# A change to a kernel

A Trainium2 kernel in Tile. Each change is traced through the code before it is run; then its result is given, and at the end why.

## The inputs

From the reference program:

~~~python
D_MODEL = 2048
BATCH = 1
SEQ = 512
DEPTH = 1
DEC_BATCH = 8
DEC_SEQ = 4
PAST_LEN = 4096
PAGE_SIZE = 128
MIX_WIDTH = D_MODEL
ATTN_WIDTH = MIX_WIDTH // 2
POOL_WIDTH = MIX_WIDTH - ATTN_WIDTH
HEAD_DIM = 64
N_HEADS_A = ATTN_WIDTH // HEAD_DIM
DILATED_CONFIGS = ((128, 1), (512, 4), (2048, 16))
MAX_WINDOW = max(w for w, _ in DILATED_CONFIGS)
BLOCK = 128
POOL_WINDOWS = (2, 4, 8, 16)
N_POOL_GROUPS = len(POOL_WINDOWS)
POOL_GROUP_DIM = POOL_WIDTH // N_POOL_GROUPS
POOL_STATE = max(POOL_WINDOWS) - 1
NUM_BUCKETS = 32
MAX_DISTANCE = MAX_WINDOW
D_FF = -(-8 * D_MODEL // (3 * 256)) * 256
IN_COLS = 3 * ATTN_WIDTH + POOL_WIDTH
EPS = 1e-6
kernel_name = "hymba_dilated_pool_decoder_step"
_drawn_inputs = setup_inputs
def setup_inputs(seed: int = 0) -> dict:
    key = jax.random.key(seed)
    ks = jax.random.split(key, 16)
    win_cache = min(MAX_WINDOW, PAST_LEN)
    nrm = jax.random.normal
    f32 = jnp.float32
    return {
        "x_prompt": nrm(ks[0], (BATCH, SEQ, D_MODEL), f32),
        "x_sample": nrm(ks[1], (DEC_BATCH, DEC_SEQ, D_MODEL), f32),
        "cache_k": nrm(ks[2], (DEPTH, DEC_BATCH, win_cache, N_HEADS_A, HEAD_DIM), f32),
        "cache_v": nrm(ks[3], (DEPTH, DEC_BATCH, win_cache, N_HEADS_A, HEAD_DIM), f32),
        "state_pool": nrm(ks[4], (DEPTH, DEC_BATCH, POOL_STATE, POOL_WIDTH), f32),
        "rel_bias": 0.5 * nrm(ks[5], (NUM_BUCKETS, N_HEADS_A), f32),
        "norm_mix": 1.0 + 0.05 * nrm(ks[6], (DEPTH, D_MODEL), f32),
        "w_in": nrm(ks[7], (DEPTH, D_MODEL, IN_COLS), f32) * D_MODEL ** -0.5,
        "w_pool": nrm(ks[8], (DEPTH, N_POOL_GROUPS, POOL_GROUP_DIM, POOL_GROUP_DIM), f32) * POOL_GROUP_DIM ** -0.5,
        "pool_scale": 1.0 + 0.05 * nrm(ks[9], (DEPTH, POOL_WIDTH), f32),
        "w_out": nrm(ks[10], (DEPTH, MIX_WIDTH, D_MODEL), f32) * MIX_WIDTH ** -0.5,
        "norm_ffn": 1.0 + 0.05 * nrm(ks[11], (DEPTH, D_MODEL), f32),
        "w_gate": nrm(ks[12], (DEPTH, D_MODEL, D_FF), f32) * D_MODEL ** -0.5,
        "w_up": nrm(ks[13], (DEPTH, D_MODEL, D_FF), f32) * D_MODEL ** -0.5,
        "w_down": nrm(ks[14], (DEPTH, D_FF, D_MODEL), f32) * D_FF ** -0.5,
        "norm_final": 1.0 + 0.05 * nrm(ks[15], (D_MODEL,), f32),
    }
def setup_inputs(seed=0):
    import zlib
    import numpy as np
    out = dict(_drawn_inputs(seed))
    spreads = {}
    factors = {}
    for name, (base, spread) in spreads.items():
        noise = np.random.default_rng([zlib.crc32(name.encode()), seed]).standard_normal(out[name].shape)
        drawn = base * np.exp(spread * noise) if base else spread * noise
        out[name] = __import__('jax').numpy.asarray(drawn.astype(out[name].dtype))
    for name, factor in factors.items():
        out[name] = (out[name] * factor).astype(out[name].dtype)
    return out
~~~

## The kernel

This version passes the check below. Parts that the changes do not touch are left out, as marked.

~~~python
import math
from collections import deque
from contextlib import ExitStack
import numpy as np
import concourse.bass as bass
import concourse.tile as tile
from concourse import mybir
F32 = mybir.dt.float32
F32R = mybir.dt.float32r
AF = mybir.ActivationFunctionType
ALU = mybir.AluOpType
AX = mybir.AxisListType
PSUM = bass.MemoryType.PSUM
DRAM = bass.MemoryType.DRAM
P = 128
DM = 2048
KT = DM // P
SEQ = 512
DB, DT = 8, 4
NS = DB * DT
TOK = SEQ + NS
HALF = TOK // 2
H, DH = 16, 64
FF = 5632
NFF = FF // P
NB = 32
WC = 2048
EPS = 1e-6
NEG = -1.0e30
CONFIGS = ((128, 1), (512, 4), (2048, 16))
POOL_W = (2, 4, 8, 16)
PST = 15
KEYS = [i for i in range(WC - 512) if i % 16 < DT] + list(range(WC - 512, WC))
NK = len(KEYS)
NJ = NK // P
NL = NK + NS
HL = NL // 2
NK1 = HL - NS
PIECE = 2048
U_ORDER = [6, 7, 4, 5, 2, 3, 0, 1]
CHUNK = 12
F_ORDER = list(range(12)) + list(range(22, 34)) + list(range(12, 21)) + list(range(34, 37)) + [21] + list(range(37, 44))
def bucket(d):
    if d < NB // 2:
        return max(d, 0)
    v = np.log(np.float32(d) / np.float32(NB // 2)) / np.float32(math.log(WC / (NB // 2))) * np.float32(NB // 2)
    return min(NB // 2 + int(v), NB - 1)
def mult(d):
    return sum(1 for w, s in CONFIGS if 0 <= d <= w and d % s == 0)
def split12(x):
    m, e = np.frexp(np.float64(x))
    hi = np.ldexp(np.round(m * 4096) / 4096, e)
    return np.float32(hi), np.float32(np.float64(x) - hi)
def constants():
    c = {}
# ... lines 56 to 94 left out
    c["ident"] = np.eye(P, dtype=np.float32)
    return c
class Stream:
    def __init__(self, nc, pool, units, width, ahead_dma, ahead_prep, held):
        self.nc, self.pool, self.units, self.width = nc, pool, units, width
        self.ahead_dma, self.ahead_prep, self.held = ahead_dma, ahead_prep, held
        self.nd = self.nh = self.np = self.nu = 0
        self.lead = 1
        self.raw, self.parts = {}, {}
    def load(self, upto):
        while self.nd < min(len(self.units), upto):
            ap = self.units[self.nd]
            t = self.pool.tile([P, self.width, P], F32, tag="raw", name="raw", bufs=self.ahead_dma)
            self.nc.sync.dma_start(t[:, :ap.shape[1]], ap)
            self.raw[self.nd] = (t, ap.shape[1])
            self.nd += 1
    def prep(self, upto):
        nc = self.nc
        bufs = self.ahead_prep + self.held + 1
        upto = min(len(self.units), upto)
        while self.np < upto:
            while self.nh < min(len(self.units), self.np + 1 + self.lead):
                self.load(self.nh + 1)
                t, n = self.raw.pop(self.nh)
                hi = self.pool.tile([P, self.width, P], F32R, tag="whi", name="whi", bufs=bufs)
                nc.scalar.activation(hi[:, :n], t[:, :n], AF.Copy)
                self.parts[self.nh] = (t, hi, n)
                self.nh += 1
            t, hi, n = self.parts[self.np]
            lo = self.pool.tile([P, self.width, P], F32R, tag="wlo", name="wlo", bufs=bufs - 1)
            nc.vector.tensor_sub(lo[:, :n], t[:, :n], hi[:, :n].bitcast(F32))
            self.parts[self.np] = (hi, lo, n)
            self.np += 1
    def next(self):
        self.prep(self.nu + 1 + self.ahead_prep)
        self.load(self.np + self.ahead_dma)
        return self.take()
    def take(self):
        r = self.parts.pop(self.nu)
        self.nu += 1
        return r
def program(ctx, tc, a):
    nc = tc.nc
    ctx.enter_context(tc.manual_schedule())
    def pool(name, side="left", **k):
        return tc.tile_pool(name=name, bufs=1, side=side, **k)
    cst = ctx.enter_context(pool("cst"))
    dr = ctx.enter_context(tc.tile_pool(name="dr", bufs=1, space=DRAM))
    pacc = ctx.enter_context(tc.tile_pool(name="pacc", bufs=1, space=PSUM))
    dma = nc.sync.dma_start
    gains = cst.tile([P, 3, KT], F32, name="gains")
    nc.scalar.dma_start(gains, a["gains"])
    ident = cst.tile([P, P], F32, name="ident")
    nc.scalar.dma_start(ident, a["ident"])
    ones = cst.tile([P, 1], F32, name="ones")
    nc.gpsimd.memset(ones, 1.0 / DM)
    fd = dr.tile([H, 640], F32, name="fd")
    mixd = [dr.tile([P, TOK], F32, name=f"mixd{i}") for i in range(KT)]
    x1d = [dr.tile([P, TOK], F32, name=f"x1d{i}") for i in range(KT)]
    def two(t):
        return t.rearrange("p (a b) -> p a b", a=2)
    def acc_tile():
        return pacc.tile([P, 2, 512], F32, tag="acc", name="acc", bufs=2)
    def mm3(acc, wh, wl, xh, xl, i, kt, start, stop):
        for h in range(2):
            c = slice(h * HALF, (h + 1) * HALF)
            o = acc[:, h, :HALF]
            nc.tensor.matmul(o, wh[:, i, :], xh[:, kt, c], start=start, stop=False)
            nc.tensor.matmul(o, wh[:, i, :], xl[:, kt, c], start=False, stop=False)
            nc.tensor.matmul(o, wl[:, i, :], xh[:, kt, c], start=False, stop=stop)
    eps = cst.tile([P, 1], F32, name="eps")
    nc.gpsimd.memset(eps, EPS)
    first = cst.tile([P, 1], F32, name="first")
    nc.scalar.activation(first, eps, AF.Copy)
    def inv_rms_steps(pool, ssum, banks, out=None):
        n = ssum.shape[1]
        full = n // P
        cols = [k * P for k in range(full)] + ([n - P] if n % P else [])
        m = banks[0][:, :len(cols)]
        for k, c in enumerate(cols):
            nc.tensor.matmul(m[:, k:k + 1], ssum[:, c:c + P], ones[:, :1], start=True, stop=True)
        yield
        v, s, r = (pool.tile([P, len(cols)], F32, name=x, tag=x) for x in ("rv", "rs", "rr"))
        nc.scalar.activation(s, m, AF.Sqrt, bias=eps)
        nc.vector.tensor_scalar(v, m, EPS, None, op0=ALU.add)
        nc.vector.reciprocal(r, s)
        nc.vector.tensor_mul(s, r, r)
        nc.vector.scalar_tensor_tensor(s, s, -0.5, v, op0=ALU.mult, op1=ALU.mult)
        nc.vector.scalar_tensor_tensor(r, s, 1.5, r, op0=ALU.add, op1=ALU.mult)
        yield
        yield
        for k, c in enumerate(cols):
            f = k * P
            w = min(P, n - f)
            o = banks[1][:, f:f + w] if f + w <= 512 else banks[0][:, :w]
            nc.tensor.matmul(o, r[:, k:k + 1].to_broadcast([P, P]), ident[:, f - c:f - c + w], start=True, stop=True)
        yield
        if out is not None:
            nc.vector.tensor_copy(out[:, :512], banks[1])
            nc.vector.tensor_copy(out[:, 512:], banks[0][:, :n - 512])
    def inv_rms(*args):
        for _ in inv_rms_steps(*args):
            pass
    UW = 4
    NU = KT // UW
# ... lines 200 to 218 left out
    hH = hp_.tile([P, KT, TOK], F32R, name="hH")
    hL = hp_.tile([P, KT, TOK], F32R, name="hL")
    rinv = hp_.tile([P, TOK], F32, name="rinv")
    ep = pa.enter_context(pool("ep"))
    psx = ExitStack()
    pS = psx.enter_context(tc.tile_pool(name="pS", bufs=1, space=PSUM))
    qT, kT, vT, spl = {}, {}, {}, {}
    def q_out(hp, acc):
        qT[hp] = ep.tile([P, TOK], F32, name="qT", tag="tA")
        nc.vector.scalar_tensor_tensor(two(qT[hp]), acc[:, :, :HALF], DH ** -0.5, two(rinv), op0=ALU.mult, op1=ALU.mult)
    def k_out(hp, acc):
        kT[hp] = ep.tile([P, TOK], F32, name="kT", tag="tB")
        nc.vector.tensor_mul(two(kT[hp]), acc[:, :, :HALF], two(rinv))
        dma(a["k"][hp], kT[hp])
    def project(acc):
        for u in range(NU):
            wh, wl, _ = ws.next()
            for i in range(UW):
                kt = UW * u + i
                mm3(acc, wh, wl, hH, hL, i, kt, kt == 0, kt == KT - 1)
                yield
    accq, acck = acc_tile(), acc_tile()
    with pool("st", side="right") as sp:
        rb33 = sp.tile([NB + 1, H], F32, name="rb33")
        nc.gpsimd.memset(rb33, 1.0)
        nc.scalar.dma_start(rb33[:NB], a["rel_bias"])
        c33 = sp.tile([NB + 1, 640], F32, name="c33")
        nc.scalar.dma_start(c33, a["c33"])
        f_sb = ep.tile([H, 640], F32, name="f_sb", tag="pm")
        ssum = sp.tile([P, TOK], F32, name="ssum")
        xts = [None] * KT
        def load_x(lo, hi):
            for kt in range(lo, hi):
                xts[kt] = sp.tile([P, TOK], F32, name="xt", tag="xt", bufs=KT)
                dma(xts[kt], a["xT"][kt])
        def norm_step(kt):
            x = xts[kt]
            gcol = gains[:, 0, kt:kt + 1]
            nc.scalar.activation(hH[:, kt, :], x, AF.Copy, scale=gcol)
            nc.vector.scalar_tensor_tensor(hL[:, kt, :], x, gcol, hH[:, kt, :].bitcast(F32), op0=ALU.mult,
                                           op1=ALU.subtract)
        def square_step(kt):
            if kt == 0:
                nc.scalar.activation(ssum, xts[kt], AF.Square)
            else:
                sq = sp.tile([P, TOK], F32, name="sq", tag="sq", bufs=2)
                nc.scalar.activation(sq, xts[kt], AF.Square)
                nc.vector.tensor_add(ssum, ssum, sq)
        load_x(0, 1)
        ws.load(2)
        load_x(1, 4)
        ws.load(4)
        load_x(4, 8)
        ws.lead = 0
        norm_step(0)
        ws.prep(2)
        norm_step(1)
        ws.load(6)
        load_x(8, 12)
        for u in range(NU):
            wq, wk = ws.take(), ws.take()
            for i in range(UW):
# ... lines 281 to 285 left out
                if i >= 2:
                    ws.prep(2 * u + 1 + i)
                    ws.load(2 * u + 5 + i)
                if kt == 3:
                    load_x(12, KT)
                for acc, w in ((accq, wq), (acck, wk)):
                    mm3(acc, w[0], w[1], hH, hL, i, kt, kt == 0, kt == KT - 1)
                if kt == 8:
                    fps = pS.tile([P, 512], F32, tag="S", name="fps")
# ... lines 295 to 302 left out
        accv = pS.tile([P, 2, 512], F32, tag="samp", name="accv")
        racc = [pS.tile([P, 512], F32, tag=t, name="racc") for t in "ST"]
        rms = inv_rms_steps(sp, ssum, racc, rinv)
        for i, _ in enumerate(project(accv)):
            if i < 8:
                square_step(8 + i)
# ... lines 309 to 315 left out
    at = ra.enter_context(pool("at", side="right"))
# ... lines 317 to 323 left out
    NBUF = 3
    loaded = deque()
    state = {"n": 0}
    rb4 = at.tile([P, H], F32, name="rb4")
    delta = at.tile([P, DT], F32, name="delta")
    bohR = at.tile([P, NL], F32R, name="bohR")
    browR = at.tile([16, NL], F32R, name="browR")
    selR = at.tile([16, P], F32R, name="selR")
    vmask = at.tile([P, 4, P], F32, name="vmask")
    sel64 = at.tile([P, 64], F32, name="sel64")
    btH = at.tile([P, 4, P], F32R, name="btH")
    btL = at.tile([P, 4, P], F32R, name="btL")
    qz = [at.tile([P, 2, 160], F32, name=f"qz{i}") for i in range(4)]
    qd = [at.tile([P, 2, 32], F32, name=f"qd{i}") for i in range(4)]
    kn = [at.tile([P, NS], F32, name=f"kn{i}") for i in range(4)]
    vn = [at.tile([P, P], F32, name=f"vn{i}") for i in range(4)]
    pt7 = at.tile([P, P], F32, name="pt7")
    rbH = at.tile([P, H], F32R, name="rbH")
    rbL = at.tile([P, H], F32R, name="rbL")
    kvp = [ra.enter_context(pool("kvp", side="right"))]
    def load_piece():
        n = state["n"]
        if n < len(pieces) and len(loaded) < NBUF:
            src = pieces[n]
            t = kvp[0].tile([P, PIECE], F32, tag="kv", name="kv", bufs=NBUF)
            w = src.shape[1] * src.shape[2]
            v = t[:, :w].rearrange("p (c k) -> p c k", c=src.shape[1])
            dma(v, src)
            loaded.append(v)
            state["n"] = n + 1
    for t in qz + qd + vn + [pt7]:
        nc.gpsimd.memset(t, 0.0)
    def setup_steps():
        for t in range(DT):
            dma(rb4[t * NB:(t + 1) * NB], a["rel_bias"])
        dma(delta, a["delta"])
        stage = kvp[0].tile([P, PIECE], F32, tag="kv", name="kv", bufs=NBUF)
# ... lines 361 to 386 left out
    def v_out(hp, acc):
        vT[hp] = at.tile([P, TOK], F32, name="vT", tag="vT", bufs=2)
        nc.vector.tensor_mul(two(vT[hp]), acc[:, :, :HALF], two(rinv))
        dma(a["v"][hp], vT[hp])
    ths = {}
    def bias_load(hp):
        ths[hp] = []
        for s in range(2):
            t = at.tile([P, SEQ], F32, name="th", tag=f"th{s}")
            dma(t, bass.AP(tensor=fd.tensor, offset=fd.offset + (2 * hp + s) * 640, ap=[[1, P], [1, SEQ]]))
            ths[hp].append(t)
    bias_load(0)
    def spread(hp):
        q, k = qT.pop(hp), kT.pop(hp)
        p = hp % 4
        for hl in range(2):
            r = slice(64 * hl, 64 * hl + 64)
            qs = q[r, SEQ:].rearrange("p (h b t) -> p h b t", h=2, b=4)
            z = qz[p][r].rearrange("p h (b c) -> p h b c", b=4)[:, :, :, 4 * hl:4 * hl + 4]
            nc.vector.tensor_copy(z, qs)
            d = qd[p][r].rearrange("p h (b c) -> p h b c", b=4)[:, :, :, 4 * hl:4 * hl + 4]
            nc.vector.tensor_copy(d, qs)
        nc.vector.tensor_copy(kn[p], k[:, SEQ:])
        spl[hp] = q, k
    def prompt_steps(hp):
        v = vT.pop(hp)
        qk = spl.pop(hp)
        qh, kh, ql, kl = (at.tile([P, SEQ], F32R, name=n, tag=n) for n in ("qh", "kh", "ql", "kl"))
        tiles4 = lambda t: t.rearrange("p (a b) -> p a b", a=4)
# ... lines 416 to 421 left out
        nc.vector.tensor_sub(kl, qk[1][:, :SEQ], kh.bitcast(F32))
        th = ths.pop(hp)
        pt = pS.tile([P, 4, P], F32, tag="S", name="tps")
        for j in range(4):
            nc.tensor.transpose(pt[:, j], v[:, j * P:(j + 1) * P], ident)
        vtok = at.tile([P, 4, P], F32, name="vtok", tag="vtok")
        nc.vector.tensor_copy(vtok, pt)
        yield
        pt = pS.tile([P, 4, P], F32, tag="T", name="tps")
# ... lines 431 to 433 left out
        ptt = [at.tile([P, 3, SEQ], F32, name="ptt", tag=f"ptt{s}") for s in range(2)]
        probs, sms = {}, {}
        def scores(i):
            w = (i + 1) * P
            c = slice(i * P, (i + 1) * P)
            ps = [pS.tile([P, 512], F32, tag=t, name="S") for t in "ST"]
            for k, (q, x) in enumerate(((qh, kh), (qh, kl), (ql, kh))):
                for s in range(2):
                    r = slice(64 * s, 64 * s + 64)
                    nc.tensor.matmul(ps[s][:, :w], q[r, c], x[r, :w], start=(k == 0), stop=(k == 2))
            for s in range(2):
                prob = at.tile([P, SEQ], F32, name="prob", tag="prob", bufs=4)
                sm = at.tile([P, 4], F32, name="sm", tag="sm", bufs=4)
                nc.vector.tensor_tensor_reduce(prob[:, :w], ps[s][:, :w], th[s][:, SEQ - w:], 1.0, NEG, op0=ALU.add,
                                               op1=ALU.max, accum_out=sm[:, 0:1])
                nc.vector.tensor_scalar(sm[:, 1:2], sm[:, 0:1], -1.0, None, op0=ALU.mult)
                nc.scalar.activation(prob[:, :w], prob[:, :w], AF.Exp, bias=sm[:, 1:2], accum_out=sm[:, 2:3])
                probs[2 * i + s], sms[2 * i + s] = prob, sm
        def scaled(n):
            w = (n // 2 + 1) * P
            sm = sms.pop(n)
            nc.vector.reciprocal(sm[:, 3:4], sm[:, 2:3])
            nc.vector.tensor_scalar(probs[n][:, :w], probs[n][:, :w], sm[:, 3:4], None, op0=ALU.mult)
        def turned(n):
            i, s = divmod(n, 2)
            prob = probs.pop(n)
            pt = pS.tile([P, 4, P], F32, tag="ST"[s], name="tps")
            for j in range(i + 1):
                nc.tensor.transpose(pt[:, j], prob[:, j * P:(j + 1) * P], ident)
            m = min(i + 1, 3)
            nc.vector.tensor_copy(ptt[s][:, :m, i * P:(i + 1) * P], pt[:, :m])
            if i == 3:
                nc.scalar.activation(ptt[s][:, 1, :P], pt[:, 3], AF.Copy)
# ... lines 467 to 481 left out
        po = pS.tile([P, 512], F32, tag="S", name="O")
# ... lines 483 to 489 left out
        m = at.tile([P, SEQ], F32, name="mp", tag="mp")
# ... lines 491 to 493 left out
    def sample_steps(g):
        ps = pS.tile([P, 2, 512], F32, tag="samp", name="SS")
# ... lines 496 to 516 left out
        sm = at.tile([P, 4], F32, name="sm", tag="sms", bufs=2)
        prob = at.tile([P, NL], F32, name="sprob", tag="sprob")
# ... lines 519 to 529 left out
        ptr = at.tile([P, NJ, P], F32, name="ptr", tag="ptr")
        for half in range(2):
            pt = pS.tile([P, 4, P], F32, tag="T", name="tps")
# ... lines 533 to 544 left out
        pot = pS.tile([P, 2, 512], F32, tag="samp", name="SO")
# ... lines 546 to 559 left out
        vm = at.tile([P, 4, P], F32, name="vm", tag="vm")
# ... lines 561 to 566 left out
        m = at.tile([P, 64], F32, name="ms", tag="ms")
# ... lines 568 to 572 left out
    PAD = 16
    psc = ep.tile([P, 8], F32, name="psc")
    rcnt = ep.tile([P, 16], F32, name="rcnt")
    sts = {}
    def state_load(ft):
        sts[ft] = ep.tile([P, DB, PST], F32, name="st", tag="st")
        dma(sts[ft], a["state"][:, ft])
    def u_out(ft, acc):
        g, w = ft // 2, POOL_W[ft // 2]
        st = sts.pop(ft)
        u = ep.tile([P, PAD + TOK], F32, name="u", tag="tA")
        nc.gpsimd.memset(u[:, :PAD], 0.0)
        nc.vector.tensor_mul(two(u[:, PAD:]), acc[:, :, :HALF], two(rinv))
        dma(a["pp"][ft], u[:, PAD + SEQ - PST:PAD + SEQ])
        yield
        uc = ep.tile([P, DB, PST + DT], F32, name="uc", tag="uc")
        nc.vector.tensor_copy(uc[:, :, :PST], st)
        nc.vector.tensor_copy(uc[:, :, PST:], u[:, PAD + SEQ:].rearrange("p (b t) -> p b t", b=DB))
        n = u_order.index(ft) + 1
        if n < len(u_order):
            state_load(u_order[n])
        dma(a["sp"][ft], uc[:, :, DT:])
        yield
        z = ep.tile([P, TOK], F32, name="z", tag="tB")
        cur, sh, lvl = u, 1, 0
        while sh < w:
            lo = PAD - (w - 2 * sh)
            nxt = ep.tile([P, PAD + SEQ], F32, name="ps", tag=f"ps{lvl % 2}")
# ... lines 601 to 609 left out
        while sh < w:
            lo = PST - (w - 2 * sh)
            nxt = ep.tile([P, DB, PST + DT], F32, name="ss", tag=f"ss{lvl % 2}")
# ... lines 613 to 617 left out
        if ft % 2 == 0:
            zH[g] = ep.tile([P, 2, TOK], F32R, name="zH", tag="zH")
            zL[g] = ep.tile([P, 2, TOK], F32R, name="zL", tag="zL")
# ... lines 621 to 623 left out
    def pool_load(g):
        wpp[g] = ep.tile([P, 2, 256], F32, name="wpr", tag="wpr")
        dma(wpp[g], a["w_pool"][:, g])
    def pool_weights(g):
        raw = wpp[g]
        wH = ep.tile([P, 2, 256], F32R, name="wpH", tag="wpH")
        wL = ep.tile([P, 2, 256], F32R, name="wpL", tag="wpL")
        nc.scalar.activation(wH, raw, AF.Copy)
        nc.vector.tensor_sub(wL, raw, wH.bitcast(F32))
        wpp[g] = (wH, wL)
    def pool_out(g, psum, done):
        wH, wL = wpp.pop(g)
        for _ in range(2):
            yield
        for n in range(2):
            m = ep.tile([P, TOK], F32, name="pm", tag="pm")
            for h in range(2):
                o = psum[0].tile([P, 512], F32, tag="ST"[h] if psum[1] == 1 else "T", name="pout", bufs=psum[1])[:, :HALF]
# ... lines 642 to 650 left out
                yield
    def run(gen, n=10 ** 6):
        r = 0
        for _ in range(n):
            r = next(gen, -1)
            if r == -1:
                return -1
        return r or 0
    def finish(queue):
        while queue:
            run(queue.pop())
    SPAN = 3 * KT
    S_FROM, S_TO = 2 * SPAN, 28 * KT
    S_STEPS, P_STEPS = 4 * 16, 36
# ... lines 665 to 668 left out
    def tick(lo, hi):
        clock["d"] += 1
        d = clock["d"]
        if d < S_FROM and d % 3 == 0:
            run(setup, 1)
        if d == S_FROM:
            run(setup)
        while prompt and clock["p"] < (d - lo) * P_STEPS / (hi - lo):
            clock["p"] += 1
            if run(prompt[0], 1) < 0:
                prompt.pop()
        while samples and clock["s"] < (d - S_FROM) * S_STEPS / (S_TO - S_FROM):
            r = run(samples[0], 1)
            if r < 0:
                samples.popleft()
            elif r == 0:
                break
            clock["s"] += 1
    for hp in range(8):
        for out in (q_out, k_out, v_out):
            acc = accv
            if hp:
                acc = acc_tile()
                for _ in project(acc):
                    tick(SPAN * hp, SPAN * hp + SPAN - 2)
            if hp or out is v_out:
                out(hp, acc)
        finish(prompt)
        clock["p"] = 0
        spread(hp)
        prompt.append(prompt_steps(hp))
        if hp % 2:
            samples.append(sample_steps(hp // 2))
    pool_load(u_order[0] // 2)
    state_load(u_order[0])
    dma(psc, a["pool_scale"])
    dma(rcnt, a["rcnt"])
    def to_dram(kt, m):
        dma(mixd[kt], m)
    def mix_in(kt, t):
        nc.scalar.activation(mH[:, kt], t, AF.Copy)
        nc.vector.tensor_sub(mL[:, kt], t, mH[:, kt].bitcast(F32))
    staged = deque()
    def mix_load():
        if mixes:
            kt = mixes.popleft()
            t = mx.tile([P, TOK], F32, name="mst", tag="mt", bufs=5)
            dma(t, mixd[kt])
            staged.append((kt, t))
    pb = ExitStack()
    ctx_b = ctx.enter_context(ExitStack())
    mixes = deque()
    pools = deque()
    pp = [pS, 1]
    for n, ft in enumerate(u_order):
        if n == 6:
            finish(prompt)
            while samples:
                run(samples.popleft())
            ra.close()
            psx.close()
            mx = ctx_b.enter_context(pool("mx", side="right"))
            mp = pb.enter_context(pool("mp", side="right"))
            mH = mp.tile([P, KT, TOK], F32R, name="mH")
            mL = mp.tile([P, KT, TOK], F32R, name="mL")
            pp[:] = [pb.enter_context(tc.tile_pool(name="pw", bufs=1, space=PSUM)), 2]
            mixes.extend(list(range(8)) + [8 + f for f in u_order[:4]])
            for _ in range(4):
                mix_load()
        acc = acc_tile()
        for i, _ in enumerate(project(acc)):
            tick(8 * SPAN, 8 * SPAN + 3 * KT)
            if pools and run(pools[0], 1) < 0:
                pools.popleft()
            if staged and i % 2 and (n > 6 or i > 5):
                mix_in(*staged.popleft())
                mix_load()
        if n % 2 == 0:
            pool_weights(ft // 2)
        elif n < 7:
            pool_load(u_order[n + 1] // 2)
        pools.append(u_out(ft, acc))
        run(pools[0], 1)
        if n % 2:
            pools.append(pool_out(ft // 2, pp, to_dram if n < 4 else mix_in))
    m_order = list(range(8)) + [8 + f for f in u_order]
    HK = KT // 2
    B11, B21, T2, T1, T3, T4 = range(6)
    bH = bL = None
    HF = NFF // 2
    class Winograd:
        P1, P2, P6, P5, P7, P4, P3 = range(7)
        ORDER = (P2, P6, P5, P7, P1, P4, P3)
        def __init__(self, pairs, raw, ops, sums, out):
            self.pairs, self.raw, self.ops, self.sums, self.out = pairs, raw, ops, sums, out
            seq = [(0, self.P1)]
            for i in range(len(pairs)):
                for p in self.ORDER:
                    seq.append((i + 1, p) if p == self.P1 else (i, p))
            self.seq = [x for x in seq if x[0] < len(pairs)]
            self.np = self.nh = self.nl = 0
            self.q, self.s, self.parts, self.bank, self.cp = {}, {}, {}, {}, {}
            self.later = deque()
        def load(self, upto):
            while self.nl < min(upto, len(self.pairs)):
                i = self.nl
                for what in ("a11", "a12", "s1", "s3", "a22"):
                    for u in range(2):
                        self.load_unit(i, what, u)
                self.nl += 1
        def load_unit(self, i, what, u):
            if (i, what, u) in self.q:
                return
            pool, tag, bufs = self.raw[{(0, "a12"): "a11", (1, "a11"): "a12"}.get((i, what), what)]
            t = pool.tile([P, UW, P], F32, name=what, tag=tag, bufs=bufs)
            w, n0, n1 = self.pairs[i]
            def part(r, c):
                k = (HK if c == 2 else 0) + UW * u
                return w[n1 if r == 2 else n0][:, k:k + UW, :]
            terms = {"a11": ((1, 1),), "a12": ((1, 2),), "a22": ((2, 2),), "s1": ((2, 1), (2, 2)),
                     "s3": ((2, 1), (1, 1))}[what]
            dma(t, part(*terms[0]))
            for x in terms[1:]:
                nc.gpsimd.dma_start(t, part(*x), accum_op=ALU.add)
            self.q[i, what, u] = t
        def prep(self, upto):
            upto = min(upto, 2 * len(self.seq))
            while self.np < upto:
                while self.nh < min(2 * len(self.seq), self.np + 2) and self.ready(self.nh):
                    self.high()
                x, hi = self.parts[self.np]
                lo = wpa.tile([P, UW, P], F32R, tag="wlo", name="wlo", bufs=4)
                nc.vector.tensor_sub(lo, x, hi.bitcast(F32))
                self.parts[self.np] = (hi, lo)
                self.np += 1
        def ready(self, n):
            (i, p), u = self.seq[n // 2], n % 2
            return p in (self.P1, self.P2) or i < self.nl
        def high(self):
            if True:
                (i, p), u = self.seq[self.nh // 2], self.nh % 2
                r = lambda what: self.q[i, what, u]
                new = lambda tag: self.sums.tile([P, UW, P], F32, name=tag, tag=tag, bufs=2)
                if p == self.P1:
                    x = r("a11")
                elif p == self.P2:
                    x = r("a12")
                elif p == self.P6:
                    x = self.s[i, u] = new("s2")
                    nc.vector.tensor_add(x, r("s1"), self.q.pop((i, "a11", u)))
                elif p == self.P5:
                    x = self.q.pop((i, "s1", u))
                elif p == self.P7:
                    x = self.q.pop((i, "s3", u))
                elif p == self.P4:
                    x = self.q.pop((i, "a22", u))
                else:
                    x = new("s4")
                    nc.vector.tensor_add(x, self.q.pop((i, "a12", u)), self.s.pop((i, u)))
                hi = wpa.tile([P, UW, P], F32R, tag="whi", name="whi", bufs=5)
                nc.scalar.activation(hi, x, AF.Copy)
                self.parts[self.nh] = (x, hi)
                self.nh += 1
        def run(self, between=None):
            for n, (i, p) in enumerate(self.seq):
                if p == self.P1:
                    self.load(i + 2)
                name = {self.P2: "Y", self.P5: "Z", self.P3: "Z"}.get(p, "X")
                start = p in (self.P1, self.P2, self.P5)
                if start:
                    self.bank[i, name] = pC.tile([P, 512], F32, name=name, tag=name, bufs=2 if name == "X" else 1)
                o = self.bank[i, name][:, :HALF]
                bh, bl = self.ops(p)
                for u in range(2):
                    self.prep(2 * n + u + 3)
                    ahead = self.nh - 1
                    if self.later and self.seq[ahead // 2][1] not in (self.P6, self.P7, self.P3):
                        self.later.popleft()()
                    wh, wl = self.parts.pop(2 * n + u)
                    for j in range(UW):
                        k = UW * u + j
                        first, last = start and k == 0, k == HK - 1
                        nc.tensor.matmul(o, wh[:, j], bh[:, k], start=first, stop=False, skip_group_check=True)
                        nc.tensor.matmul(o, wh[:, j], bl[:, k], start=False, stop=False, skip_group_check=True)
                        nc.tensor.matmul(o, wl[:, j], bh[:, k], start=False, stop=last, skip_group_check=True)
                if between:
                    between(n)
                self.out(self, i, p, o)
    fc = ExitStack()
    pC = None
    gd = [dr.tile([P, 2, TOK], F32, name=f"gd{i}") for i in range(HF)]
    pairs = [(a[w], p, p + HF) for p in range(HF) for w in ("w_gate", "w_up")]
    raws = {"a11": (wpa, "raw", 4)}
    ops = {}
    cur = {}
    def ff_out(wn, i, p, o):
        if p == wn.P1:
            cur[i] = (fp if i % 4 == 0 else mx).tile([P, 2, TOK], F32, name="gu", tag="h" if i % 2 == 0 else "t")
        r = cur[i]
        c = lambda x, y: r[:, x, y * HALF:(y + 1) * HALF]
        if p in (wn.P1, wn.P6, wn.P7):
            t = fp.tile([P, HALF], F32, name="cp", tag=f"cp{p}")
            nc.scalar.activation(t, o, AF.Copy)
            wn.cp[i, p] = t
        if p == wn.P2:
            nc.vector.tensor_add(c(0, 0), o, wn.cp.pop((i, wn.P1)))
        elif p == wn.P7:
            nc.vector.scalar_tensor_tensor(c(1, 1), wn.bank[i, "Z"][:, :HALF], -1.0, wn.cp.pop((i, wn.P7)),
                                           op0=ALU.mult, op1=ALU.subtract)
        elif p == wn.P4:
            nc.scalar.activation(c(1, 0), o, AF.Copy, scale=-1.0)
        elif p == wn.P3:
            nc.vector.tensor_add(c(0, 1), o, wn.cp.pop((i, wn.P6)))
            for n in range(2):
                wn.later.append(lambda n=n: nc.vector.tensor_mul(r[:, n], r[:, n], rinv2))
            if i % 2 == 0:
                wn.later.append(lambda: nc.scalar.activation(r, r, AF.Silu))
            else:
                g = cur.pop(i - 1)
                del cur[i]
                for n in range(2):
                    wn.later.append(lambda n=n: nc.vector.tensor_mul(g[:, n], g[:, n], r[:, n]))
                wn.later.append(lambda: dma(gd[i // 2], g))
    xs = {}
    nts = [nt for i in range(HK) for nt in (i, i + HK)]
    def load_x2(n):
        if n < KT:
            xs[n] = mx.tile([P, TOK], F32, name="xr", tag="mt", bufs=5)
            dma(xs[n], a["xT"][nts[n]])
    later = deque()
    def flush(n=10 ** 6):
        while later and n:
            later.popleft()()
            n -= 1
    wn = Winograd(pairs, raws, lambda p: ops[p], None, ff_out)
    load_x2(0)
    for n, nt in enumerate(nts):
        load_x2(n + 1)
        acc = acc_tile()
        for u in range(NU):
            wh, wl, _ = ws.next()
            flush(3)
            if n == KT - 1 and u == 0:
                for w in ("a11", "a12"):
                    wn.load_unit(0, w, 0)
                    wn.load_unit(0, w, 1)
            if n == KT - 1 and u == NU - 1:
                wn.prep(2)
            for i in range(UW):
                j = UW * u + i
                if pools and run(pools[0], 1) < 0:
                    pools.popleft()
                mm3(acc, wh, wl, mH, mL, i, m_order[j], j == 0, j == KT - 1)
        if bH is None:
            assert not pools
            pa.close()
            bp = ctx_b.enter_context(pool("bp"))
            bH = [bp.tile([P, HK, HALF], F32R, name=f"bH{i}", tag=f"bH{i}") for i in range(6)]
            bL = [bp.tile([P, HK, HALF], F32R, name=f"bL{i}", tag=f"bL{i}") for i in range(6)]
            rinv2 = bp.tile([P, TOK], F32, name="rinv2")
            ssum2 = bp.tile([P, TOK], F32, name="ssum2")
        if n == KT - 1:
            wn.prep(3)
        x1 = mx.tile([P, TOK], F32, name="x1", tag="mt", bufs=5)
        nc.vector.tensor_add(two(x1), acc[:, :, :HALF], two(xs.pop(n)))
        dma(x1d[nt], x1)
        if n % 2 == 0:
            h = mx.tile([P, 2, TOK], F32, name="h", tag="h")
        later.append(lambda n=n, nt=nt, h=h, x1=x1:
                     nc.scalar.activation(h[:, n % 2], x1, AF.Copy, scale=gains[:, 1, nt:nt + 1]))
        def square(n=n, x1=x1):
            if n == 0:
                nc.scalar.activation(ssum2, x1, AF.Square)
            else:
                sq = mx.tile([P, TOK], F32, name="sq2", tag="mt", bufs=5)
                nc.scalar.activation(sq, x1, AF.Square)
                later.append(lambda: nc.vector.tensor_add(ssum2, ssum2, sq))
        later.append(square)
        if n % 2:
            t = mx.tile([P, 4, HALF], F32, name="t", tag="t")
            q = lambda i, j, h=h: h[:, i, j * HALF:(j + 1) * HALF]
            subs = [(q(0, 0), 1.0, q(0, 1)), (q(1, 1), -1.0, t[:, 0]), (q(1, 1), 1.0, q(0, 1)), (q(1, 0), -1.0, t[:, 1])]
            xs6 = [q(0, 0), q(1, 0), t[:, 1], t[:, 0], t[:, 2], t[:, 3]]
            k = n // 2
            high = lambda b, k=k, x=xs6: nc.scalar.activation(bH[b][:, k], x[b], AF.Copy)
            low = lambda b, k=k, x=xs6: nc.vector.tensor_sub(bL[b][:, k], x[b], bH[b][:, k].bitcast(F32))
            sub = lambda i, s=subs, t=t: nc.vector.scalar_tensor_tensor(t[:, i], *s[i], op0=ALU.mult, op1=ALU.subtract)
            todo = [(high, B11), (high, B21), (sub, 0), (sub, 1), (low, B11), (low, B21), (high, T2), (high, T1),
                    (low, T2), (low, T1), (sub, 2), (sub, 3), (high, T3), (high, T4), (low, T3), (low, T4)]
            later.extend([lambda f=f, x=x: f(x) for f, x in todo])
    flush(8)
    wn.prep(4)
    flush(3)
    pb.close()
    fp = fc.enter_context(pool("fp", side="right"))
    pC = fc.enter_context(tc.tile_pool(name="pC", bufs=1, space=PSUM))
    for w in ("a12", "s1", "s3", "a22"):
        raws[w] = (fp, w, 4)
    wn.sums = fp
    wn.load(1)
    b22H = fp.tile([P, HK, HALF], F32R, name="b22H")
    b22L = fp.tile([P, HK, HALF], F32R, name="b22L")
    for p, n in ((wn.P1, B11), (wn.P2, B21), (wn.P6, T2), (wn.P5, T1), (wn.P7, T3), (wn.P4, T4)):
        ops[p] = (bH[n], bL[n])
    ops[wn.P3] = (b22H, b22L)
    b22 = {}
    rms = deque()
    def between(n):
        if n in (1, 2):
            flush(5)
        if n == 3:
            racc = acc_tile()
            rms.append(inv_rms_steps(fp, ssum2, (racc[:, 0], racc[:, 1]), rinv2))
        if rms and run(rms[0], 1) < 0:
            rms.popleft()
        if 1 <= n < 5:
            for k in (2 * n - 2, 2 * n - 1):
                b22[k] = mx.tile([P, HALF], F32, name="b22", tag="mt", bufs=5)
                dma(b22[k], x1d[HK + k][:, HALF:])
        if 3 <= n < 7:
            for k in (2 * n - 6, 2 * n - 5):
                gcol = gains[:, 1, HK + k:HK + k + 1]
                nc.scalar.activation(b22H[:, k], b22[k], AF.Copy, scale=gcol)
                nc.vector.scalar_tensor_tensor(b22L[:, k], b22[k], gcol, b22H[:, k].bitcast(F32), op0=ALU.mult,
                                               op1=ALU.subtract)
    ws2 = Stream(nc, wpa, [a["w_down"][nt][:, k:k + UW, :] for c, n in chunks[:-1] for nt in range(KT)
                           for k in range(c, c + n, UW)], UW, 4, 2, 2)
    parts = {}
    def load_g(ci):
        c0, n = chunks[ci]
        groups, staged = [], deque()
        parts[ci] = groups
        def split():
            f, t, (gH, gL) = staged.popleft()
            nc.scalar.activation(gH[:, f], t, AF.Copy)
            return lambda: nc.vector.tensor_sub(gL[:, f], t, gH[:, f].bitcast(F32))
        low = None
        for f in range(n):
            if f % UW == 0:
                b = 3 * (ci % 2) + f // UW
                groups.append(tuple(bp.tile([P, UW, TOK], F32R, name=f"g{x}{b}", tag=f"b{x}{b}") for x in "HL"))
            t = mx.tile([P, TOK], F32, name="gst", tag="mt", bufs=5)
            ff = F_ORDER[c0 + f]
            dma(t, gd[ff % HF][:, ff // HF])
            staged.append((f % UW, t, groups[-1]))
            if low:
                low()
                low = None
            if len(staged) > 2:
                low = split()
            yield
        while low or staged:
            if low:
                low()
            low = split() if staged else None
            yield
    g0 = load_g(0)
    N1 = len(wn.seq)
    def between1(n):
        between(n)
        if n == N1 - 2:
            ws2.load(4)
        if n >= N1 - 8:
            run(g0, 1)
    wn.run(between1)
    ws2.prep(2)
    fc.close()
    fq = ctx.enter_context(pool("fq", side="right"))
    pac2 = ctx.enter_context(tc.tile_pool(name="pac2", bufs=1, space=PSUM))
    x2 = fq.tile([P, KT, TOK], F32, name="x2")
    ssum3 = fq.tile([P, TOK], F32, name="ssum3")
    flip = [0]
    def acc4():
        flip[0] ^= 1
        if flip[0]:
            return pac2.tile([P, 2, 512], F32, tag="acc2", name="acc2", bufs=2)
        return acc_tile()
    lastw, lastr = {}, {}
    def last_load(nt):
        if nt < KT:
            lastr[nt] = wpa.tile([P, UW, P], F32, tag="raw", name="raw", bufs=4)
            dma(lastr[nt], a["w_down"][nt][:, chunks[-1][0]:, :])
    def last_high(nt):
        if nt < KT:
            if nt % 4 == 0:
                b = (1, 2, 4, 5)[nt // 4]
                lastw[nt // 4] = [bp.tile([P, 17, P], F32R, name=f"w{x}{b}", tag=f"b{x}{b}") for x in "HL"]
            nc.scalar.activation(lastw[nt // 4][0][:, nt % 4 * UW:(nt % 4 + 1) * UW], lastr[nt], AF.Copy)
    def last_low(nt):
        if nt < KT:
            h, l = (x[:, nt % 4 * UW:(nt % 4 + 1) * UW] for x in lastw[nt // 4])
            nc.vector.tensor_sub(l, lastr.pop(nt), h.bitcast(F32))
    for ci, (c0, n) in enumerate(chunks[:-1]):
        groups = parts.pop(ci)
        ahead = load_g(ci + 1)
        for nt in range(KT):
            if ci == 0:
                dma(x2[:, nt], x1d[nt])
            acc = acc4()
            for u in range(n // UW):
                if ci == nt == 0:
                    run(g0, 10 ** 6 if u == n // UW - 1 else 2)
                wh, wl, _ = ws2.next()
                gH, gL = groups[u]
                for i in range(UW):
                    k = UW * u + i
                    mm3(acc, wh, wl, gH, gL, i, i, k == 0, k == n - 1)
            if nt > 0:
                run(ahead, 1)
            if ci == 0 and wn.later:
                wn.later.popleft()()
            nc.vector.tensor_add(two(x2[:, nt]), acc[:, :, :HALF], two(x2[:, nt]))
            if ci == len(chunks) - 2 and nt >= KT - 3:
                last_load(nt - KT + 3)
                if nt == KT - 1:
                    last_high(0)
                    last_high(1)
                    last_low(0)
    (gH, gL), = parts.pop(len(chunks) - 1)
    todo, squares = deque(), deque()
    def scaled(rinv3, h, nt, n):
        o = x2[:, nt:nt + n, h * HALF:(h + 1) * HALF]
        nc.vector.tensor_mul(o, o, rinv3[:, None, :].to_broadcast([P, n, HALF]))
        dma(a["y"][nt:nt + n, :, h * HALF:(h + 1) * HALF].rearrange("n p c -> p n c"), o)
    for h in range(2):
        c = slice(h * HALF, (h + 1) * HALF)
        for nt in range(KT):
            if h == 0:
                last_load(nt + 3)
                last_high(nt + 2)
                last_low(nt + 1)
            o = acc4()[:, 0, :HALF]
            wh, wl = lastw[nt // 4]
            for i in range(UW):
                j = nt % 4 * UW + i
                nc.tensor.matmul(o, wh[:, j], gH[:, i, c], start=(i == 0), stop=False)
                nc.tensor.matmul(o, wh[:, j], gL[:, i, c], start=False, stop=False)
                nc.tensor.matmul(o, wl[:, j], gH[:, i, c], start=False, stop=(i == UW - 1))
            x = x2[:, nt, c]
            nc.vector.tensor_add(x, o, x)
            if squares:
                nc.vector.tensor_add(*squares.popleft())
            if nt == 0:
                nc.scalar.activation(ssum3[:, c], x, AF.Square)
            else:
                sq = fq.tile([P, HALF], F32, name="sq3", tag="sq3", bufs=2)
                nc.scalar.activation(sq, x, AF.Square)
                squares.append((ssum3[:, c], ssum3[:, c], sq))
            nc.scalar.activation(x, x, AF.Copy, scale=gains[:, 2, nt:nt + 1])
            if todo and nt > 1:
                todo.popleft()()
        racc = acc_tile()
# ... lines 1121 to 1126 left out
def kernel(**inputs):
# ... lines 1128 to 1131 left out
    def tiles(w):
        k, n = w.shape
        return con(w.reshape(k // P, P, n // P, P).transpose(2, 1, 0, 3))
    x = np.concatenate([i["x_prompt"][0], i["x_sample"].reshape(NS, DM)], 0)
    ins = constants()
# ... lines 1137 to 1156 left out
    a = {n: nc.dram_tensor(n, v.shape, mybir.dt.from_np(v.dtype), kind="ExternalInput").ap() for n, v in ins.items()}
    for n, s in outs.items():
        a[n] = nc.dram_tensor(n, s, F32, kind="ExternalOutput").ap()
# ... lines 1160 to 1166 left out
    sp = res["sp"].reshape(8 * P, DB, PST).transpose(1, 2, 0)
    return (con(y[:SEQ])[None], con(y[SEQ:]).reshape(DB, DT, DM),
            con(k[:SEQ]).reshape(1, 1, SEQ, H, DH), con(v[:SEQ]).reshape(1, 1, SEQ, H, DH), con(pp)[None, None],
            con(k[SEQ:]).reshape(1, DB, DT, H, DH), con(v[SEQ:]).reshape(1, DB, DT, H, DH), con(sp)[None])
~~~

## The check

Each version is built for the chip and then run in the instruction-level simulator with its race detector on. The run must end, and the outputs must be finite and agree with the reference within bounds. A version can fail by a data race, a semaphore race, a deadlock, NaN or inf, wrong values, a read of memory that it has not written, or a refusal by the build. The simulator fills memory that was never written with NaN and refuses most reads of bytes that still belong to an earlier tile. Tile gives a tile its slot at its first write; tiles of one tag take their slots in the order in which the code first writes them, while other ready work may be reordered; a deadlock over slots is found when the kernel is built.

## Change 1, to the kernel above

~~~diff
--- before.py
+++ after.py
@@ -761,11 +761,11 @@
         ORDER = (P2, P6, P5, P7, P1, P4, P3)
         def __init__(self, pairs, raw, ops, sums, out):
             self.pairs, self.raw, self.ops, self.sums, self.out = pairs, raw, ops, sums, out
-            seq = [(0, self.P1)]
+            seq = [(0, self.P1), (0, self.P2), (1, self.P1), (1, self.P2)]
             for i in range(len(pairs)):
                 for p in self.ORDER:
                     seq.append((i + 1, p) if p == self.P1 else (i, p))
-            self.seq = [x for x in seq if x[0] < len(pairs)]
+            self.seq = [x for n, x in enumerate(seq) if x[0] < len(pairs) and x not in seq[:n]]
             self.np = self.nh = self.nl = 0
             self.q, self.s, self.parts, self.bank, self.cp = {}, {}, {}, {}, {}
             self.later = deque()
@@ -788,8 +788,9 @@
             terms = {"a11": ((1, 1),), "a12": ((1, 2),), "a22": ((2, 2),), "s1": ((2, 1), (2, 2)),
                      "s3": ((2, 1), (1, 1))}[what]
             dma(t, part(*terms[0]))
-            for x in terms[1:]:
-                nc.gpsimd.dma_start(t, part(*x), accum_op=ALU.add)
+            if i:
+                for x in terms[1:]:
+                    nc.gpsimd.dma_start(t, part(*x), accum_op=ALU.add)
             self.q[i, what, u] = t
         def prep(self, upto):
             upto = min(upto, 2 * len(self.seq))
@@ -803,7 +804,8 @@
                 self.np += 1
         def ready(self, n):
             (i, p), u = self.seq[n // 2], n % 2
-            return p in (self.P1, self.P2) or i < self.nl
+            needs = {self.P1: "a11", self.P2: "a12", self.P6: "a22"}
+            return p not in needs or (i, needs[p], u) in self.q
         def high(self):
             if True:
                 (i, p), u = self.seq[self.nh // 2], self.nh % 2
@@ -815,7 +817,12 @@
                     x = r("a12")
                 elif p == self.P6:
                     x = self.s[i, u] = new("s2")
-                    nc.vector.tensor_add(x, r("s1"), self.q.pop((i, "a11", u)))
+                    if i == 0:
+                        nc.vector.tensor_add(r("s1"), r("s1"), r("a22"))
+                    nc.vector.tensor_add(x, r("s1"), r("a11"))
+                    if i == 0:
+                        nc.vector.tensor_add(r("s3"), r("s3"), r("a11"))
+                    del self.q[i, "a11", u]
                 elif p == self.P5:
                     x = self.q.pop((i, "s1", u))
                 elif p == self.P7:
@@ -965,6 +972,9 @@
     for w in ("a12", "s1", "s3", "a22"):
         raws[w] = (fp, w, 4)
     wn.sums = fp
+    for w in ("a11", "a12"):
+        for u in range(2):
+            wn.load_unit(1, w, u)
     wn.load(1)
     b22H = fp.tile([P, HK, HALF], F32R, name="b22H")
     b22L = fp.tile([P, HK, HALF], F32R, name="b22L")
@@ -1029,7 +1039,7 @@
         if n == N1 - 2:
             ws2.load(4)
         if n >= N1 - 8:
-            run(g0, 1)
+            run(g0, 2)
     wn.run(between1)
     ws2.prep(2)
     fc.close()
~~~

### Trace

1. The hunks.
- `__init__`: `seq` begins (0,P1),(0,P2),(1,P1),(1,P2), and duplicates are dropped. It touches banks X/Y/Z and tags `cp*`, `h`, `t`.
- `load_unit`: for i = 0, s1 and s3 get only their first term.
- `ready`: tests `q` for a11, a12 or a22.
- `high`: for pair 0, P6 adds a22 into s1 and a11 into s3; `del self.q[i, "a11", u]` replaces the pop.
- Before `wn.load(1)`: four early loads of pair 1, all in `fp` tag `a12`.
- `between1`: `run(g0, 2)`.

2. The new sequence is 0 (0,P1), 1 (0,P2), 2 (1,P1), 3 (1,P2), 4 (0,P6), 5 (0,P5), 6 (0,P7), 7 (0,P4), 8 (0,P3), 9 (1,P6), 10 (1,P5), 11 (1,P7), 12 (2,P1), 13 (1,P4), 14 (1,P3), 15 (2,P2). The old one had (1,P1) at 5, (1,P2) at 8 and (1,P6) at 9.

3. Do the banks hold? X has two bufs: pair 0 and pair 1 take them. Pair 2 takes X at index 12, after (0,P4) at 7. Y is read by `c(0, 0)` at index 1 before (1,Y) is opened at 3. Z is pair 0's from 5 to 8, then pair 1's from 10. Each group starts in its own bank, so no `start` clears another's bits. `cp0` of pair 0 is read at index 1 and rewritten at 2. The banks close.

4. Are the sums right? Pair 0's s1 is (2,1), then `r("s1") + r("a22")`; s2 = s1 + a11; s3 = (2,1) + (1,1). These are the `terms` the DMA accumulated for the other pairs. P5 is high-split at units 10 and 11 and P7 at 12 and 13, both after units 8 and 9. The operands are F32 SBUF tiles, and Tile adds the waits between the instructions that write and read them. The values close.

5. Does a missing `parts` entry arise? `wn.prep(4)` reaches np = 3 and asks `ready(4)`, which is (1,P1) with (1,a11,0) not in `q`: false, and nh stays 4, which is enough. Later, unit 4 finds (1,a11,0) from the early `load_unit` calls. Unit 8 finds a22 from `wn.load(1)`. Unit 24 finds (2,a11,0). No KeyError.

6. Does `cur[1]` overwrite `mx` tag `t` too soon? After nt step 15 `later` holds 18 entries, 19 with the square's add. `flush(8)` and `flush(3)` leave 8. `between(1)` takes 5 and `between(2)` takes 3. `cur[1]` is first written in `ff_out` at index 3. T2 is complete before index 4, and T3/T4 are complete before 6 and 7. rinv2 finishes at `between(7)` and is used after 8. That closes.

7. Now the raw slots. `load_unit` maps (1,"a11") to tag `a12`, and (0,"a12") to the `wpa` tag `raw`. So before `run`, `raw` holds (0,a11)x2 and (0,a12)x2, while tag `a12` with 4 bufs holds (1,a11,0), (1,a11,1), (1,a12,0), (1,a12,1): full. `wn.load(1)` gives pair 0's s1, s3 and a22. At n = 0, `self.load(i + 2)` is load(2): pair 1's s1, s3 and a22, filling four bufs each. All find free slots.

8. At n = 2 (i = 1, P1) comes load(3), formerly at n = 5. On the sync queue it writes (2,a11,0) and (2,a11,1) into `raw`, then (2,a12,0) and (2,a12,1) into tag `a12`, then s1, s3 and a22.
When is a `raw` slot freed? (0,a11,0) is last read by the unit-8 adds. `prep(2*2+1+3)` = prep(8) makes unit 8 at n = 2, u = 1. Those adds need only earlier loads, so this wait can end.

9. When is an `a12` slot freed? (1,a11,0) is last read by `nc.vector.tensor_add(x, r("s1"), r("a11"))` for (1,P6), unit 18. At n = 7, u = 0, prep(17) stops at nh = 18; at u = 1, prep(18) lets nh reach 19, so unit 18 is issued there. (1,a12) lasts longer still, until P3 at index 14. So the DMA of (2,a12,0), issued at n = 2, waits for a VectorE instruction issued at n = 7.

10. A write issued before its slot's release is not by itself a cycle. In the old order (2,a12,0) was issued at n = 5 and also waited for unit 18, and nothing needed by VectorE before unit 18 stood behind it on sync. The question is what stands behind it now.
`between(n)` issues `dma(b22[k], x1d[HK + k][:, HALF:])` for 1 <= n < 5: n = 1 gives k = 0, 1; n = 2 gives k = 2, 3; n = 3 gives 4, 5; n = 4 gives 6, 7. `between(2)` runs after load(3), since load comes at the head of the trip. So b22[2] to b22[7] sit behind (2,a12,0) on the sync queue. In the old order all eight preceded load(3).

11. Who reads b22[2]? `if 3 <= n < 7` at n = 4 gives k = 2, 3: a ScalarE activation into `b22H[:, 2]`, then a VectorE `scalar_tensor_tensor` into `b22L[:, 2]`. Both are issued at n = 4, ahead of unit 18's add on VectorE at n = 7. The Trainium skill's PSUM page says the ScalarE and VectorE queues are strict FIFO, and its DMA page says a DMA's semaphore wait sits on the issuing sequencer. So:
- (2,a12,0) on sync waits for VectorE unit 18;
- VectorE unit 18 stands behind b22L[2];
- b22L[2] waits for the b22[2] load;
- the b22[2] load stands behind (2,a12,0) on sync.
The cycle is closed. It is broken if the sync order is not kept; `ctx.enter_context(tc.manual_schedule())` asks for the written order.

12. Could another slot serve (2,a12,0)? The tag's four tiles are all live until unit 18 at the earliest. Nor does the tag contain pair 0's a12. No escape there.

13. The g0 hunk: two steps per trip from N1-8. Group 1 (slot of B21) is first written at step 7, trip N1-5, after (L,P2) at N1-6. Group 2 (slot of T2) is first written at step 11, trip N1-3, after P6 at N1-5. B11 is free after N1-9. The `gd` tiles read are 0 to 11, stored long before. This closes.

14. Weighing: arithmetic, banks, `later` and g0 hold. The fault is the slot cycle between tag `a12` on the sync queue and the b22 loads. It depends on no timing, only on queue order as written. The remaining doubt is whether the builder would move the b22 loads forward past the blocked load despite the manual schedule. The forecast is a deadlock over slots, found at the build.

Verdict before the run: it deadlocks (chance of passing: 14 in 100).

### Result

The version deadlocked.

~~~text
DeadlockException: Deadlock detected!
Tile a12_9052 (needed by I-9053, InstDMACopy from kernel.py::790) is waiting for a slot of tag 'a12' (without tag= or offset=, a tile's tag is its name) of pool 'fp' (bufs=4); all of that tag's slots are held by a11_8937, a11_8939, a12_8941, a12_8943.
If the tiles on a line above must be live at the same time, raise bufs= for their tag or give some of them another tag.
  line 1170, in kernel: with tile.TileContext(nc) as tc, ExitStack() as ctx:
~~~

## Trying a fix

Step 11 closes this cycle. a12_9052, needed by I-9053, is likely (2,a12,0); a11_8937, a11_8939, a12_8941 and a12_8943 are pair 1's four early units. The repair must issue `load(3)` after trip 4's last b22 loads.

~~~diff
--- before.py
+++ after.py
@@ -839,6 +839,8 @@
         def run(self, between=None):
             for n, (i, p) in enumerate(self.seq):
-                if p == self.P1:
+                if p == self.P1 and n != 2:
                     self.load(i + 2)
+                if n == 5:
+                    self.load(3)
                 name = {self.P2: "Y", self.P5: "Z", self.P3: "Z"}.get(p, "X")
                 start = p in (self.P1, self.P2, self.P5)
~~~

At trip 5 all eight b22 loads precede (2,a12,0) on sync, so VectorE can reach unit 18 at trip 7 and release its slot. Pair 2 is first prepared at unit 24, around trip 10, after its loads are issued. `load(4)` stays at trip 12. The new sequence and early loads remain. The main risk is a hidden fault in the reordered start or the doubled g0 steps; the recount finds none. Chance of passing: 85 in 100.

The patched version passed the check.

The run confirms that the slot cycle is gone and that the reordered start and doubled g0 steps pass with it; no run tested those hunks alone, and the patched version was not run on a chip. The patch cures the fault for the check, giving up three trips of lead for `load(3)`. "The repair must issue `load(3)` after" is too strong: issuing the b22 loads before it would also break the cycle.

## Why change 1 failed

The rule that decides it comes from the code and the message. Under `manual_schedule` the sync queue keeps its written order, so a load waiting for a slot holds back every DMA behind it, and the instruction that frees the slot must not wait for any of those, either directly or through what stands ahead of it on its own queue. In the kernel before the change, `load(3)` at n = 5 came after the last b22 load at n = 4.

On a chip. The build stops while the instructions are being ordered, so no program exists and nothing reaches a chip.

The trace in hindsight. The forecast was right, and by the true cause. Steps 8 to 11 decided it, and they hold. The result settles the doubt of step 14: the builder did not move the b22 loads ahead of the blocked load. The patched version passed with the new sequence, the early loads and the g0 hunk in place, which agrees with steps 2 to 7 and 13 but proves none of them separately.

To carry over. When a reordering makes a prefetch issue earlier under a manual schedule, find the instruction that frees its slot, then check whether that instruction, or one that it must wait for, needs any DMA written behind that prefetch on the same queue.
